# A change to a kernel

A Trainium2 kernel in Tile. Each change is traced through the code before it is run; then its result is given, and at the end why.

## The inputs

From the reference program:

~~~python
D_MODEL = 1024
BATCH = 1
SEQ = 512
DEPTH = 2
GRID_W = 64
CTX_LEN = 256
HEAD_DIM = 64
ROPE_BASE = 10000.0
EPS = 1e-6
NEG_INF = -1e30
Q_BLOCK = 128
MLA_HEADS = 8
MLA_NOPE = 64
MLA_ROPE = 32
MLA_V = 64
MLA_Q_RANK = 256
MLA_KV_RANK = 128
MLA_IN = MLA_Q_RANK + MLA_KV_RANK + MLA_ROPE
NA_HEADS = 8
NA_KR_MAX = 8
NA_KC = 16
NA_CB = 16
NA_KB = 2 * NA_KC
SWA_HEADS = 16
SWA_KV_HEADS = 2
SWA_WINDOW = 128
SWA_BLOCK = 128
D_FF = (-(-8 * D_MODEL // 3) + 255) // 256 * 256
EVEN_IN = MLA_IN + 3 * NA_HEADS * HEAD_DIM
EVEN_OUT = MLA_HEADS * MLA_V + NA_HEADS * HEAD_DIM
ODD_IN = (SWA_HEADS + 2 * SWA_KV_HEADS) * HEAD_DIM
ODD_OUT = SWA_HEADS * HEAD_DIM
N_EVEN = (DEPTH + 1) // 2
N_ODD = DEPTH // 2
kernel_name = 'hybrid_mla_natten_swa_dit'
_drawn_inputs = setup_inputs
def setup_inputs(seed: int = 0) -> dict:
    key = jax.random.key(seed)
    ks = jax.random.split(key, 20)
    nrm = jax.random.normal
    f32 = jnp.float32
    return {
        'x': nrm(ks[0], (BATCH, SEQ, D_MODEL), f32),
        'c': nrm(ks[1], (BATCH, D_MODEL), f32),
        'ctx': nrm(ks[2], (BATCH, CTX_LEN, D_MODEL), f32),
        'c_ctx': nrm(ks[3], (D_MODEL,), f32),
        'mod_w': nrm(ks[4], (DEPTH, D_MODEL, 6 * D_MODEL), f32) * (0.5 * D_MODEL ** -0.5),
        'mod_b': nrm(ks[5], (DEPTH, 6 * D_MODEL), f32) * 0.02,
        'even_w_in': nrm(ks[6], (N_EVEN, D_MODEL, EVEN_IN), f32) * D_MODEL ** -0.5,
        'mla_q_norm': 1.0 + 0.02 * nrm(ks[7], (N_EVEN, MLA_Q_RANK), f32),
        'mla_kv_norm': 1.0 + 0.02 * nrm(ks[8], (N_EVEN, MLA_KV_RANK), f32),
        'mla_w_q_up': nrm(ks[9], (N_EVEN, MLA_Q_RANK, MLA_HEADS * (MLA_NOPE + MLA_ROPE)), f32) * MLA_Q_RANK ** -0.5,
        'mla_w_uk': nrm(ks[10], (N_EVEN, MLA_HEADS, MLA_KV_RANK, MLA_NOPE), f32) * MLA_NOPE ** -0.5,
        'mla_w_uv': nrm(ks[11], (N_EVEN, MLA_HEADS, MLA_KV_RANK, MLA_V), f32) * MLA_KV_RANK ** -0.5,
        'na_rel_bias': 0.2 * nrm(ks[12], (N_EVEN, NA_HEADS, 2 * NA_KR_MAX - 1, 2 * NA_KC - 1), f32),
        'even_w_out': nrm(ks[13], (N_EVEN, EVEN_OUT, D_MODEL), f32) * EVEN_OUT ** -0.5,
        'odd_w_in': nrm(ks[14], (N_ODD, D_MODEL, ODD_IN), f32) * D_MODEL ** -0.5,
        'swa_sinks': nrm(ks[15], (N_ODD, SWA_HEADS), f32),
        'odd_w_out': nrm(ks[16], (N_ODD, ODD_OUT, D_MODEL), f32) * ODD_OUT ** -0.5,
        'ffn_w_gate_up': nrm(ks[17], (DEPTH, D_MODEL, 2 * D_FF), f32) * D_MODEL ** -0.5,
        'ffn_w_down': nrm(ks[18], (DEPTH, D_FF, D_MODEL), f32) * D_FF ** -0.5,
        'final_norm': 1.0 + 0.02 * nrm(ks[19], (D_MODEL,), f32),
    }
def setup_inputs(seed=0):
    import zlib
    import numpy as np
    out = dict(_drawn_inputs(seed))
    spreads = {}
    factors = {'mla_q_norm': 8.0,
     'mla_kv_norm': 8.0,
     'na_rel_bias': 8.0,
     'swa_sinks': 28.791,
     'final_norm': 8.108}
    for name, (base, spread) in spreads.items():
        noise = np.random.default_rng([zlib.crc32(name.encode()), seed]).standard_normal(out[name].shape)
        drawn = base * np.exp(spread * noise) if base else spread * noise
        out[name] = jnp.asarray(drawn.astype(out[name].dtype))
    for name, factor in factors.items():
        out[name] = (out[name] * factor).astype(out[name].dtype)
    return out
~~~

## The kernel

This version passes the check below.

~~~python
from collections import deque
from contextlib import ExitStack
import numpy as np
import concourse.bass as bass
from concourse import mybir
from concourse._compat import with_exitstack
F32 = mybir.dt.float32
F32R = mybir.dt.float32r
AF = mybir.ActivationFunctionType
ALU = mybir.AluOpType
AX = mybir.AxisListType
P = 128
D = 1024
KT = D // P
NL = 512
NX = 256
NT = NL + NX
GW = 64
CB = 16
NBLK = 4
EPS = 1e-6
BIG = -1e30
NFF = 22
CHUNKS = ((0, 6), (6, 6), (12, 5), (17, 5))
MLA_SCALE = 96.0 ** -0.5
LOWEST = -3.0e38
LATS = slice(0, NL)
CTXS = slice(NL, NT)
BUFS = dict(b=27, raw=4, st=12, wr=3, wh=3, wl=3, p=5, ph=4, pl=4, sm=12, nb=3)
PBUFS = dict(s=3, t=2, o=1, d=2)
LAG = 1
BG = ((0, 0.5, 1, 2, 0), 4, 2)
STEPS = ((3, 5, 4, 5), 2, 2)
HALVES = (slice(0, 256), slice(256, 512))
SWAP8 = [(i // 16) * 16 + (i % 16 + 8) % 16 for i in range(32)]
SWAP16 = [(i + 16) % 32 for i in range(32)]
def span(n):
    return max(0, n - 1), min(NBLK, n + 2)
@with_exitstack
def hybrid_kernel(ctx: ExitStack, tc, I, out):
    nc = tc.nc
    sb = ctx.enter_context(tc.tile_pool(name="sb", bufs=1))
    ps = ctx.enter_context(tc.tile_pool(name="ps", bufs=1, space=bass.MemoryType.PSUM))
    dr = ctx.enter_context(tc.tile_pool(name="dr", bufs=1, space=bass.MemoryType.DRAM))
    count = [0]
    def T(tag, shape, dt=F32):
        count[0] += 1
        return sb.tile(shape, dt, tag=tag, name=f"{tag}_{count[0]}", bufs=BUFS.get(tag, 1))
    def B(dt=F32, tag="b"):
        return T(tag, [P, NT], dt)
    def PS(tag):
        count[0] += 1
        return ps.tile([P, 512], F32, tag=tag, name=f"ps{tag}_{count[0]}", bufs=PBUFS[tag])
    ring = [0]
    def PG():
        ring[0] += 1
        return PS("stsdtsd"[ring[0] % 7])
    def dma(o, i):
        return nc.sync.dma_start(f(o), f(i))
    V, S, G, PE = nc.vector, nc.scalar, nc.gpsimd, nc.tensor
    def f(ap):
        return ap.bitcast(F32) if ap.dtype == F32R else ap
    def const(name, shape, dt=F32):
        t = T(name if dt is F32 else "nb", shape, F32)
        dma(t, I[name])
        if dt is F32:
            return t
        r = T(name + "_r", shape, dt)
        S.copy(r, t)
        return r
    cond = T("cond", [P, 2, D])
    for v in range(2):
        G.dma_start(cond[:, v, :], I["cond"][v].partition_broadcast(P))
    X = [B() for _ in range(KT)]
    for k in range(KT):
        dma(X[k][:, LATS], I["xc"][k, :, LATS])
    modb = const("modb", [P, 96])
    ident_r = const("ident", [P, P], F32R)
    ident = f(ident_r)
    eps = T("eps", [P, 1])
    V.memset(eps, EPS)
    ones = T("ones", [P, P])
    V.memset(ones, 1.0)
    zeros = T("zeros", [P, 1])
    G.memset(zeros, 0.0)
    for v in range(2):
        S.activation(cond[:, v, :], cond[:, v, :], AF.Silu)
    raw, MOD = {}, {}
    def mod_tile(l, comp, m, vecs):
        w = T("wr", [P, D])
        dma(w, I["mod_w"][l * 48 + comp * 8 + m])
        for v in vecs:
            if m == 0:
                raw[l, comp, v] = T("raw", [P, 8]), T(f"mod{l}{comp}{v}", [P, 8])
            r, t = (x[:, m : m + 1] for x in raw[l, comp, v])
            junk = T("pl", [P, D], mybir.dt.bfloat16)
            V.tensor_tensor_reduce(out=junk, in0=w, in1=cond[:, v, :], op0=ALU.mult, op1=ALU.add, scale=1.0, scalar=0.0,
                                   accum_out=r)
            at = l * 48 + comp * 8 + m
            V.scalar_tensor_tensor(t, r, 1.0 if comp in (1, 4) else 0.0, modb[:, at : at + 1],
                                   op0=ALU.add, op1=ALU.add)
            MOD[l, comp, v, m] = t
            yield
    def all_mods():
        for comp in (2, 4, 3, 5):
            for m in range(KT):
                yield from mod_tile(0, comp, m, (0, 1))
        for comp in (1, 0):
            for m in range(KT):
                yield from mod_tile(1, comp, m, (0, 1))
        for comp in (2, 4, 3, 5):
            for m in range(KT):
                yield from mod_tile(1, comp, m, (0,))
    mods = all_mods()
    def bg(n=1):
        for _ in range(n):
            next(mods, None)
    def need(l, comp):
        while (l, comp, 0 if l else 1, KT - 1) not in MOD:
            bg()
    def load_w(src, kt, m, eng=None):
        r = T("wr", [P, kt * m])
        dma(r, src)
        h = T("wh", [P, kt, m], F32R)
        hf = h.rearrange("p k m -> p (k m)")
        S.copy(hf, r)
        lo = T("wl", [P, kt, m], F32R)
        (eng or V).tensor_tensor(lo.rearrange("p k m -> p (k m)"), r, f(hf), op=ALU.subtract)
        return h, lo
    def mm3(outs, w, mov, first=True, last=True):
        wh, wl = w
        n = len(mov)
        for o, c in outs:
            for k, (mh, ml) in enumerate(mov):
                PE.matmul(o, wh[:, k], mh[:, c], start=first and k == 0, stop=False)
                PE.matmul(o, wh[:, k], ml[:, c], start=False, stop=False)
                PE.matmul(o, wl[:, k], mh[:, c], start=False, stop=last and k == n - 1)
    def banks(cols, get, rows=P):
        return [(get()[:rows, : c.stop - c.start], c) for c in cols]
    def PQ():
        return PS("d")
    outs = [0, None]
    def PO():
        outs[0] += 1
        return outs[1][:, HALVES[outs[0] % 2]]
    def split(src, eng=None, dst=None):
        p, n = src.shape
        h, lo = dst or (B(F32R), B(F32R))
        S.copy(h[:p, :n], src)
        (eng or V).tensor_tensor(lo[:p, :n], src, f(h[:p, :n]), op=ALU.subtract)
        return h, lo
    def rstd(srcs, nfeat, c, r, get=PQ, tag="p"):
        n = c.stop - c.start
        acc = B(tag=tag)
        S.activation(acc[:, :n], srcs[0][:, c], AF.Square)
        for s in srcs[1:]:
            t = B(tag=tag)
            S.activation(t[:, :n], s[:, c], AF.Square)
            V.tensor_tensor(acc[:, :n], acc[:, :n], t[:, :n], op=ALU.add)
        m, d = n // P, get()
        col, diag = T("sm", [P, 6, 2]), B(tag=tag)
        col = col.rearrange("p a b -> p (a b)")[:, :m]
        for i in range(m):
            PE.matmul(d[:, i : i + 1], acc[:, i * P : (i + 1) * P], ones[:, :1], start=True, stop=True)
        S.activation(col, d[:, :m], AF.Sqrt, bias=eps, scale=1.0 / nfeat)
        V.reciprocal(col, col)
        V.tensor_tensor(diag[:, :n].rearrange("p (a b) -> p a b", b=P), ident.unsqueeze(1).to_broadcast([P, m, P]),
                        col.unsqueeze(2).to_broadcast([P, m, P]), op=ALU.mult)
        for i in range(0, n, 512):
            w = min(512, n - i)
            d = get()
            PE.matmul(d[:, :w], ones, diag[:, i : i + w], start=True, stop=True)
            S.copy(r[:, c.start + i : c.start + i + w], d[:, :w])
    def modulate(dst, src, k, r, l, comp, v, c):
        t = B(tag="p")
        h, lo = dst
        sc, sh = MOD[l, comp + 1, v, k], MOD[l, comp, v, k]
        V.scalar_tensor_tensor(t[:, c], src[:, c], sc, r[:, c], op0=ALU.mult, op1=ALU.mult)
        S.activation(h[:, c], t[:, c], AF.Identity, bias=sh, scale=1.0)
        V.scalar_tensor_tensor(lo[:, c], t[:, c], sh, f(h[:, c]), op0=ALU.add, op1=ALU.subtract)
    def normed(src, l, comp, streams, get):
        r = B()
        res = [(B(F32R), B(F32R)) for _ in range(KT)]
        for c, v in streams:
            rstd(src, D, c, r, get)
            for k in range(KT):
                modulate(res[k], src[k], k, r, l, comp, v, c)
        return res
    def rope(dst, src, tabs, swap, scale=1.0, tag="b"):
        p = src.shape[0]
        x, y = B(tag=tag), B(tag=tag)
        S.activation(x[:p, LATS], src, AF.Copy, scale=scale)
        V.stream_shuffle(y[:p, LATS], x[:p, LATS], mask=swap)
        G.tensor_tensor(x[:p, LATS], x[:p, LATS], tabs[:p, 0, :], op=ALU.mult)
        G.tensor_tensor(y[:p, LATS], y[:p, LATS], tabs[:p, 1, :], op=ALU.mult)
        G.tensor_tensor(dst, x[:p, LATS], y[:p, LATS], op=ALU.add)
    def put_v(v, kt, src):
        n = src.shape[1]
        d = v[:, kt * P : (kt + n) * P].rearrange("p (t x) -> p t x", x=P)
        S.copy(d[:, :, :64], src)
        V.tensor_tensor(d[:, :, 64:], src, f(d[:, :, :64]), op=ALU.subtract)
    def finish_pair(po, dn, nq):
        rc, hl = T("sm", [P, 6, 2]), T("sm", [P, 6, 4], F32R)
        h, lo = (hl.rearrange("p q (s x) -> p q s x", x=2)[:, :nq, :, x] for x in range(2))
        V.reciprocal(rc[:, :nq], dn[:, :nq])
        V.tensor_copy(h, rc[:, :nq])
        V.tensor_tensor(lo, rc[:, :nq], f(h), op=ALU.subtract)
        rows = B(F32R, "p")
        for q0, n in ((0, 4), (4, 2))[: 1 if nq == 4 else 2]:
            c = slice(q0 * P, (q0 + n) * P)
            d = PS("t")
            for i in range(n):
                PE.matmul(d[:4, i * P : (i + 1) * P], hl[:, q0 + i, :], ident_r, start=True, stop=True)
            S.copy(rows[:4, c], d[:4, : n * P])
            d = PS("t")
            PE.matmul(d[:, : n * P], sel, rows[:4, c], start=True, stop=True)
            V.tensor_tensor(po[:, c], po[:, c], d[:, : n * P], op=ALU.mult)
    def turned(blocks):
        n = len(blocks) * P
        o = PS("t")
        for i, b in enumerate(blocks):
            PE.transpose(o[:, i * P : (i + 1) * P], b, ident)
        h, lo = T("ph", [P, 512], F32R), T("pl", [P, 512], F32R)
        S.copy(h[:, :n], o[:, :n])
        V.tensor_tensor(lo[:, :n], o[:, :n], f(h[:, :n]), op=ALU.subtract)
        return h, lo
    def weighted(o, v, ps_qk, qtiles):
        kts = sorted({kt for _, kt in ps_qk}, key=lambda kt: (kt < 4, kt))
        qtiles = list(qtiles)
        units, cur = [], []
        for kt in kts:
            qs = [q for q in qtiles if (q, kt) in ps_qk]
            if len(cur) + len(qs) > 4:
                units.append(cur)
                cur = []
            cur += [(kt, q) for q in qs]
        units.append(cur)
        for u in units:
            h, lo = turned([ps_qk[q, kt] for kt, q in u])
            i = 0
            while i < len(u):
                kt = u[i][0]
                n = sum(1 for x in u if x[0] == kt)
                c = slice((u[i][1] - qtiles[0]) * P, (u[i][1] - qtiles[0] + n) * P)
                w = v[:, kt * P : (kt + 1) * P]
                PE.matmul(o[:, c], w, h[:, i * P : (i + n) * P], start=kt == kts[0], stop=False)
                PE.matmul(o[:, c], w, lo[:, i * P : (i + n) * P], start=False, stop=kt == kts[-1])
                i += n
    def gather_out(side, o, dst):
        n = dst.shape[1]
        t = T("pl", [P, 512])
        a, b = 64 * side, 64 - 64 * side
        S.copy(t[a : a + 64, :n], o[b : b + 64, :n])
        V.tensor_tensor(dst[a : a + 64], o[a : a + 64, :n], t[a : a + 64, :n], op=ALU.add)
    def exps(p, c, nm, dn):
        S.activation(p[:, c], p[:, c], AF.Exp, bias=nm, scale=-1.0, accum_out=dn)
    def take(p, c, s, bias, start, nm):
        V.tensor_tensor_reduce(out=p[:, c], in0=s, in1=bias, op0=ALU.add, op1=ALU.min, scale=-1.0, scalar=start,
                               accum_out=nm)
    def latent_job(qs, side, scores, v, reach, bias, start, dn, mx, dst):
        sc = PS("s")
        for i, n in enumerate(qs):
            scores(sc[:, i * NX : (i + 1) * NX], n, CTXS)
        blocks = {}
        for i, n in enumerate(qs):
            a, z = reach(n)
            w = (z - a) * P
            s = PS("s")[:, :w]
            scores(s, n, slice(a * P, z * P))
            p = B(tag="p")
            take(p, slice(w, w + NX), sc[:, i * NX : (i + 1) * NX], zeros.to_broadcast([P, NX]), start, mx(n))
            take(p, slice(0, w), s, bias(n), mx(n), mx(n))
            exps(p, slice(0, w + NX), mx(n), dn(n))
            for j, kt in enumerate([*range(a, z), 4, 5]):
                blocks[n, kt] = p[:, j * P : (j + 1) * P]
        yield
        o = PO()
        weighted(o, v, blocks, qs)
        gather_out(side, o, dst)
    def context_job(side, scores, v, dn, mx, dst):
        sc = PS("s")
        p = B(tag="p")
        blocks = {}
        for i in range(2):
            c = slice(i * NX, (i + 1) * NX)
            scores(sc[:, c], 4 + i, CTXS)
            take(p, c, sc[:, c], zeros.to_broadcast([P, NX]), -LOWEST, mx(4 + i))
            exps(p, c, mx(4 + i), dn(4 + i))
            for j in range(2):
                blocks[i, 4 + j] = p[:, i * NX + j * P : i * NX + (j + 1) * P]
        yield
        o = PO()
        weighted(o, v, blocks, [0, 1])
        gather_out(side, o, dst)
    def head(side, scores, v, reach, bias, start, sums, mins, po, ctx_q, then=None):
        def dn(q):
            return sums[:, q, side : side + 1]
        def mx(q):
            return mins[:, q, side : side + 1]
        def last(job):
            yield from job
            if then:
                beside(then)
        if ctx_q:
            yield context_job(side, scores, v, dn, mx, po[:, CTXS])
        for half in range(2):
            qs = (2 * half, 2 * half + 1)
            job = latent_job(qs, side, scores, v, reach, bias, start, dn, mx, po[:, HALVES[half]])
            yield last(job) if half else job
    side_work = deque()
    def step(n=1):
        for _ in range(n):
            while side_work:
                try:
                    next(side_work[0])
                    break
                except StopIteration:
                    side_work.popleft()
    def drain(gen=None):
        while side_work and (gen is None or gen in side_work):
            step()
    rate, len_jobs = [(0, 0)], [1]
    def attend(jobs, lag=LAG):
        todo_j = deque()
        outs[1] = PS("o")
        for j in jobs:
            next(j)
            todo_j.append(j)
            n, units = rate[0]
            bg(int(len_jobs[0] * units) - int((len_jobs[0] - 1) * units))
            len_jobs[0] += 1
            step(n - n // 2)
            if len(todo_j) > lag:
                next(todo_j.popleft(), None)
            step(n // 2)
        for j in todo_j:
            next(j, None)
    def new_q():
        return [T("st", [P, NT], F32R) for _ in range(2)]
    def new_k():
        return [(T("st", [P, NT], F32R), T("st", [P, NT], F32R)) for _ in range(2)]
    def put_q(ts, scale):
        def use(src, c):
            for side, t in enumerate(ts):
                r, x = slice(64 * side, 64 * side + 64), slice(64 - 64 * side, 128 - 64 * side)
                if scale is None:
                    S.copy(t[r, c], src[r])
                    G.tensor_tensor(t[x, c], src[r], f(t[r, c]), op=ALU.subtract)
                    continue
                S.activation(t[r, c], src[r], AF.Copy, scale=scale)
                V.scalar_tensor_tensor(t[x, c], src[r], scale, f(t[r, c]), op0=ALU.mult, op1=ALU.subtract)
        return use
    def put_k(ks):
        def use(src, c):
            for side, (k1, k2) in enumerate(ks):
                r, x = slice(64 * side, 64 * side + 64), slice(64 - 64 * side, 128 - 64 * side)
                S.copy(k1[r, c], src[r])
                S.copy(k1[x, c], src[r])
                V.tensor_tensor(k2[r, c], src[r], f(k1[r, c]), op=ALU.subtract)
                V.tensor_tensor(k2[x, c], src[r], f(k1[r, c]), op=ALU.subtract)
        return use
    def put(t, rows=P, scale=1.0):
        def use(src, c):
            S.activation(t[:rows, c], src, AF.Copy, scale=scale)
        return use
    def stacked_scores(t1, ks):
        def scores(o, q, keys):
            x = t1[:, q * P : (q + 1) * P]
            PE.matmul(o, x, ks[0][:, keys], start=True, stop=False)
            PE.matmul(o, x, ks[1][:, keys], start=False, stop=True)
        return scores
    r = B()
    rstd(X, D, LATS, r, lambda: PS("t"))
    A = [(B(F32R), B(F32R)) for _ in range(KT)]
    def load_start(k):
        w = T("wr", [P, 768])
        dma(w, I["w_start"][k])
        return split(w, dst=(T("wh", [P, 768], F32R), T("wl", [P, 768], F32R)))
    def three(o, a, b, first, last):
        PE.matmul(o, a[0], b[0], start=first, stop=False)
        PE.matmul(o, a[0], b[1], start=False, stop=False)
        PE.matmul(o, a[1], b[0], start=False, stop=last)
    def start_products(k, c, ov, oqk):
        w = load_start(k)
        wv = [x[:, :512] for x in w]
        for i, o in enumerate(ov):
            tok = slice(c.start + i * P, c.start + (i + 1) * P)
            three(o, [x[:, tok] for x in A[k]], wv, k == 0, k == KT - 1)
        for i, o in enumerate(oqk):
            three(o, [x[:, 512 + i * P : 640 + i * P] for x in w], [x[:, c] for x in A[k]], k == 0, k == KT - 1)
    ov = [PS("s"), PS("s"), PS("s"), PS("t")]
    oqk = [PS("d"), PS("d")]
    for k in range(KT):
        for comp in (1, 0):
            for _ in mod_tile(0, comp, k, (0, 1)):
                pass
        dma(X[k][:, CTXS], I["xc"][k, :, CTXS])
        modulate(A[k], X[k], k, r, 0, 0, 0, LATS)
        start_products(k, LATS, ov, oqk)
    sel = const("sel", [4, P], F32R)
    rstd(X, D, CTXS, r, lambda: PS("t"))
    for k in range(KT):
        modulate(A[k], X[k], k, r, 0, 0, 1, CTXS)
    VN = [[B(F32R) for _ in range(2)] for _ in range(4)]
    def put_vs(vs, kt, o):
        for h in range(8):
            put_v(vs[h // 2][h % 2], kt, o[:, 64 * h : 64 * h + 64].unsqueeze(1))
    t1, ks = new_q(), new_k()
    put_q(t1, 0.125)(oqk[0], LATS)
    put_k(ks)(oqk[1], LATS)
    for t in range(4):
        put_vs(VN, t, ov[t])
    ov = [PS("s"), PS("s")]
    oqk = [PS("d")[:, :NX], PS("t")[:, :NX]]
    for k in range(KT):
        start_products(k, CTXS, ov, oqk)
    put_q(t1, 0.125)(oqk[0], CTXS)
    put_k(ks)(oqk[1], CTXS)
    for t in range(2):
        put_vs(VN, 4 + t, ov[t])
    def project(src, use, cols=(LATS, CTXS), m=P, every=2):
        w = load_w(src, KT, m)
        for c in cols:
            o, _ = banks([c], PQ, m)[0]
            for k in range(KT):
                mm3([(o, c)], (w[0][:, k : k + 1], w[1][:, k : k + 1]), A[k : k + 1], k == 0, k == KT - 1)
                if k % every == every - 1:
                    yield
            use(o, c)
    def beside(gen):
        side_work.append(gen)
        return gen
    def nb_tiles(h):
        ts = [T("nb", [P, 640]) for _ in range(2)]
        for i in range(2):
            dma(ts[i], I["nb"][h, i])
        cut = (slice(0, 256), slice(256, 640), slice(0, 384), slice(384, 640))
        return lambda n: ts[n // 2][:, cut[n]]
    def put_rope(t, tabs, swap, rows=P, scale=1.0, tag="b"):
        def use(src, c):
            if c is LATS:
                rope(t[:rows, c], src, tabs, swap, scale, tag)
            else:
                S.activation(t[:rows, c], src, AF.Copy, scale=scale)
        return use
    def gained(tiles, g0):
        r = B()
        rstd(tiles, P * len(tiles), slice(0, NT), r, tag="b")
        res = []
        for i, t in enumerate(tiles):
            V.scalar_tensor_tensor(t, t, gains[:, g0 + i : g0 + i + 1], r, op0=ALU.mult, op1=ALU.mult)
            res.append(split(t, G))
        return res
    rope0 = const("rope0", [P, 2, NL])
    gains = const("mla_gain", [P, 3])
    ON, lat_raw, kr = [], [], []
    sets = [(t1, ks)]
    def na_operands(p):
        sets.append((new_q(), new_k()))
        yield from project(I["w_in0"][p], put_q(sets[p][0], 0.125))
        yield from project(I["w_in0"][p + 4], put_k(sets[p][1]))
    def latent_raw(i):
        lat_raw.append(B())
        yield from project(I["w_in0"][8 + i], put(lat_raw[i]))
    def finish(po, sums, nq):
        finish_pair(po, sums, nq)
        yield
    def cut(w, a, m):
        return w[0][:, :, a : a + m], w[1][:, :, a : a + m]
    def up(w, mov, use):
        for c in (LATS, CTXS):
            o = banks([c], PQ)
            mm3(o, w, mov)
            use(*o[0])
            yield
    VM, KR, QR, KA, QA = [], [], [], [], []
    kn, qn, wu = [], [], {}
    ROPE, NOPE, USED = (slice(64, 96), slice(32, 64)), (slice(0, 64), slice(64, 128)), (slice(0, 96), slice(0, 128))
    def latent_key():
        kr.append(B())
        yield from project(I["w_kr"], put_rope(kr[0], rope0, SWAP8, 32, tag="p"), m=32)
    def latent_norms():
        wu["ckv"] = gained(lat_raw[2:], 2)
        yield
        wu["cq"] = gained(lat_raw[:2], 0)
        yield
    def mla_prepare():
        wu["kv"] = load_w(I["w_ukv"], 2, 512, G)
        w = load_w(I["w_qr"], 2, 256, G)
        wu["qn"] = load_w(I["w_qn"], 2, 512, G)
        KR.extend(split(kr[0][:32, :NT], G))
        VM.extend([B(F32R) for _ in range(2)] for _ in range(4))
        yield
        yield from pair_ups(0)
        for i in range(2):
            t = B()
            yield from up(cut(w, i * P, P), wu["cq"], put_rope(t, rope0, SWAP8, scale=MLA_SCALE))
            QR.append(split(t, G))
    def pair_ups(p):
        kn.append(B())
        qn.append(B())
        wk = wu["kv"]
        yield from up(cut((wk[0][:, 0:1], wk[1][:, 0:1]), p * P, P), wu["ckv"], put(kn[p]))
        yield from up(cut(wu["qn"], p * P, P), wu["cq"], put(qn[p], scale=MLA_SCALE))
        for t0, n in ((0, 4), (4, 2)):
            o = PQ()
            for i in range(n):
                tok = slice((t0 + i) * P, (t0 + i + 1) * P)
                three(o[:, i * P : (i + 1) * P], [x[:, tok] for x in wu["ckv"][0]],
                      [x[:, 1, p * P : (p + 1) * P] for x in wk], True, True)
            for s in range(2):
                put_v(VM[p][s], t0, o[:, : n * P].rearrange("p (t x) -> p t x", x=P)[:, :, 64 * s : 64 * s + 64])
            yield
    def na_jobs():
        for p in range(4):
            gs = [beside(na_operands(p + 1))] if p < 3 else []
            gs += [beside(latent_raw(i)) for i in ((), (0, 1), (2,), ())[p]]
            if p == 2:
                gs += [beside(latent_key())]
            if p == 3:
                beside(latent_norms())
                beside(mla_prepare())
            rate[0] = STEPS[0][p], BG[0][p]
            po = B()
            sums, mins = T("sm", [P, 6, 2]), T("sm", [P, 6, 2])
            for s in range(2):
                t1, ks = sets[p]
                yield from head(s, stacked_scores(t1[s], ks[s]), VN[p][s], span, nb_tiles(2 * p + s), -LOWEST, sums, mins,
                                po, True, finish(po, sums, 6) if s else None)
            for g in gs:
                drain(g)
            ON.append(po)
    attend(na_jobs())
    drain()
    KA += [[T("st", [P, NT], F32R) for _ in range(2)] for _ in range(2)]
    QA += [[[T("st", [P, NT], F32R) for _ in range(2)] for _ in range(2)] for _ in range(2)]
    for t in [*KA[1], *QA[1][0], *QA[1][1]]:
        S.copy(t[:32], zeros[:32].to_broadcast([32, NT]))
    for s in range(2):
        for i in range(2):
            S.copy(KA[s][i][ROPE[s]], f(KR[i][:32]))
    def latent_operands(h):
        p, s = divmod(h, 2)
        r, u = NOPE[s], USED[s]
        rr = slice(32 * (h % 4), 32 * (h % 4) + 32)
        (ka, kc), (qa, qb) = KA[s], QA[s][p % 2]
        for x, (hi, lo) in ((kn[p], (ka, kc)), (qn[p], (qa, qb))):
            S.copy(hi[r], x[r])
            G.tensor_tensor(lo[r], x[r], f(hi[r]), op=ALU.subtract)
        G.dma_start(qa[ROPE[s]], QR[h // 4][0][rr])
        G.dma_start(qb[ROPE[s]], QR[h // 4][1][rr])
        def scores(o, q, keys):
            q = slice(q * P, (q + 1) * P)
            PE.matmul(o, qa[u, q], ka[u, keys], start=True, stop=False)
            PE.matmul(o, qb[u, q], ka[u, keys], start=False, stop=False)
            PE.matmul(o, qa[u, q], kc[u, keys], start=False, stop=True)
        return scores
    OM, O = [], []
    def mla_jobs():
        rate[0] = STEPS[1], BG[0][4]
        ready = [latent_operands(0), latent_operands(1)]
        for h in range(8):
            p, s = divmod(h, 2)
            if s == 0:
                g = beside(pair_ups(p + 1)) if p < 3 else None
                po = B()
                sums, mins = T("sm", [P, 6, 2]), T("sm", [P, 6, 2])
            yield from head(s, ready[h], VM[p][s], lambda n: (0, 4), lambda n: zeros.to_broadcast([P, NL]), -LOWEST, sums,
                            mins, po, True, finish(po, sums, 6) if s else None)
            if s == 0 and g:
                drain(g)
            if h < 6:
                ready.append(latent_operands(h + 2))
            if h == 6:
                O.extend(split(o) for o in ON)
            if s == 1:
                OM.append(po)
    attend(mla_jobs())
    drain()
    need(0, 2)
    H = []
    for k in range(KT):
        t = B()
        dma(t, I["xc"][k])
        H.append(t)
    O += [split(o, dst=(B(F32R, "st"), B(F32R))) for o in OM]
    def add_residual(m, o, l, comp, v, c, dst=None):
        g = MOD[l, comp, v, m]
        if dst is None or v:
            V.scalar_tensor_tensor((dst or H[m])[:, c], o, g, H[m][:, c], op0=ALU.mult, op1=ALU.add)
            return
        d = dst[:, c].rearrange("p (r n c) -> p n r c", n=4, r=8)
        for n in range(NBLK):
            b = slice(n * P, (n + 1) * P)
            V.scalar_tensor_tensor(d[:, n], o[:, b].rearrange("p (r c) -> p r c", r=8), g,
                                   H[m][:, b].rearrange("p (r c) -> p r c", r=8), op0=ALU.mult, op1=ALU.add)
    def output(src, mov, l, comp, streams, dst=None):
        for c, v in streams:
            for m in range(KT):
                w = load_w(src(m), len(mov), P)
                o = banks([c], PG)
                mm3(o, w, mov)
                add_residual(m, o[0][0], l, comp, v, c, dst and dst[m])
                bg(BG[2])
    STREAMS0 = ((LATS, 0), (CTXS, 1))
    STREAMS1 = ((HALVES[0], 0), (HALVES[1], 0))
    output(lambda m: I["w_out0"][m], O, 0, 2, STREAMS0)
    def ffn(l, streams):
        need(l, 3)
        need(l, 4)
        a = normed(H, l, 3, streams, PG)
        wide = [c for c, _ in streams] if l == 0 else [LATS]
        for ci, (k0, kc) in enumerate(CHUNKS):
            hs = []
            for j in range(k0, k0 + kc):
                cols = [c for c, _ in streams] if j < 2 else wide
                s = B(tag="p")
                dst = [B(F32R, "st") for i in range(2)]
                og = banks(cols, PG)
                mm3(og, load_w(I["w_gu"][l, j, 0], KT, P), a)
                for o, c in og:
                    S.activation(s[:, c], o, AF.Silu)
                ou = banks(cols, PG)
                mm3(ou, load_w(I["w_gu"][l, j, 1], KT, P), a)
                for o, c in ou:
                    V.tensor_tensor(s[:, c], s[:, c], o, op=ALU.mult)
                    S.copy(dst[0][:, c], s[:, c])
                    V.tensor_tensor(dst[1][:, c], s[:, c], f(dst[0][:, c]), op=ALU.subtract)
                hs.append(dst)
                bg(BG[1])
            need(l, 5)
            src = lambda m: I["w_dn"][l, m, :, k0 * P : (k0 + kc) * P]
            if ci < len(CHUNKS) - 1:
                for m in range(KT):
                    o = banks(wide, PG)
                    mm3(o, load_w(src(m), kc, P), hs)
                    for i, (x, c) in enumerate(o):
                        add_residual(m, x, l, 5, i, c)
            else:
                new = [B() for _ in range(KT)] if l == 0 else None
                output(src, hs, l, 5, streams, new)
        return new
    H = ffn(0, STREAMS0)
    need(1, 0)
    need(1, 1)
    A = normed(H, 1, 0, STREAMS0, PG)
    parked = []
    for k in range(KT):
        t = dr.tile([P, NL], F32, name=f"parked{k}")
        dma(t, H[k][:, LATS])
        parked.append(t)
    rope1 = T("rope0", [P, 2, NL])
    dma(rope1, I["rope1"])
    mask = T("nb", [P, 384])
    dma(mask, I["swa_mask"])
    sink_bc = const("sink_bc", [P, 16])
    sink_neg = T("sink_neg", [P, 16])
    V.tensor_scalar(sink_neg, sink_bc, -1.0, None, op0=ALU.mult)
    k32, v32, KS = B(), B(), new_k()
    beside(project(I["w_in1"][8], put_rope(k32, rope1, SWAP16)))
    drain()
    put_k(KS)(k32, slice(0, NT))
    beside(project(I["w_in1"][9], put(v32)))
    drain()
    VS = [B(F32R), B(F32R)]
    for t in range(6):
        o = PS("t")
        PE.transpose(o[:, :P], v32[:, t * P : (t + 1) * P], ident)
        for s in range(2):
            put_v(VS[s], t, o[:, :P].rearrange("p (t x) -> p t x", x=P)[:, :, 64 * s : 64 * s + 64])
    def swa_bias(n):
        a, z = span(n)
        return mask[:, (a - n + 1) * P : (z - n + 1) * P]
    sets = {}
    def swa_queries(p):
        q, sets[p] = B(), new_q()
        yield from project(I["w_in1"][p], put_rope(q, rope1, SWAP16, scale=0.125), (LATS,))
        put_q(sets[p], None)(q[:, LATS], LATS)
    OS, O = [], []
    def swa_finish(p, po, sums, mins):
        extra = T("sm", [P, 4, 2])
        for s in range(2):
            S.activation(extra[:, :, s], mins[:, :4, s], AF.Exp, bias=sink_bc[:, 2 * p + s : 2 * p + s + 1], scale=1.0)
        V.tensor_tensor(sums[:, :4], sums[:, :4], extra, op=ALU.add)
        finish_pair(po, sums, 4)
        yield
    def swa_jobs():
        for p in range(8):
            kv = p // 4
            g = beside(swa_queries(p + 2)) if p < 6 else None
            po = B()
            sums, mins = T("sm", [P, 6, 2]), T("sm", [P, 6, 2])
            for s in range(2):
                h = 2 * p + s
                yield from head(s, stacked_scores(sets[p][s], KS[kv]), VS[kv], span, swa_bias, sink_neg[:, h : h + 1], sums,
                                mins, po, False, swa_finish(p, po, sums, mins) if s else None)
            if g:
                drain(g)
            OS.append(po)
    beside(swa_queries(0))
    beside(swa_queries(1))
    drain()
    rate[0] = STEPS[2], 0
    attend(swa_jobs())
    drain()
    need(1, 2)
    H = []
    for k in range(KT):
        t = B()
        dma(t[:, LATS], parked[k])
        H.append(t)
    O = [split(o[:, LATS], dst=(B(F32R, "st"), B(F32R))) for o in OS]
    output(lambda m: I["w_out1"][m], O, 1, 2, STREAMS1)
    ffn(1, STREAMS1)
    fn = const("final_norm", [P, 8])
    r = B()
    for c in HALVES:
        rstd(H, D, c, r, PG)
        for m in range(KT):
            o = B(tag="p")
            V.scalar_tensor_tensor(o[:, c], H[m][:, c], fn[:, m : m + 1], r[:, c], op0=ALU.mult, op1=ALU.mult)
            dma(out[m, :, c], o[:, c])
def _panels(w, m=P):
    k, n = w.shape
    return np.ascontiguousarray(w.reshape(k // P, P, n // m, m).transpose(2, 1, 0, 3)).reshape(n // m, P, -1)
def _rope_table(pos, half, rep):
    inv = (np.float32(10000.0) ** (-np.arange(0, half, 2, dtype=np.float32) / np.float32(half))).astype(np.float32)
    rows = []
    for x in pos:
        ang = inv[:, None] * x.astype(np.float32)[None, :]
        c, s = np.cos(ang), np.sin(ang)
        rows.append(np.stack([np.concatenate([c, c]), np.concatenate([-s, s])], axis=1))
    return np.ascontiguousarray(np.tile(np.concatenate(rows), (rep, 1, 1)).astype(np.float32))
def _arrange(a):
    t = np.arange(NL)
    n, rr, cc = t // 128, (t // CB) % 8, t % CB
    perm = rr * GW + n * CB + cc
    r = {}
    xc = np.concatenate([a["x"][0][perm], a["ctx"][0]], axis=0)
    r["xc"] = xc.T.reshape(KT, P, NT)
    r["cond"] = np.concatenate([a["c"], a["c_ctx"][None]], axis=0)
    r["mod_w"] = a["mod_w"].transpose(0, 2, 1).reshape(96, P, D)
    r["modb"] = a["mod_b"].reshape(96, P).T
    w = a["even_w_in"][0]
    mla, na = w[:, :416], w[:, 416:]
    r["w_in0"] = _panels(np.concatenate([na[:, :1024], mla[:, :384]], axis=1))
    r["w_kr"] = _panels(mla[:, 384:], 32)[0]
    r["w_start"] = np.concatenate([na[:, 1024:], na[:, :128], na[:, 512:640]], axis=1).reshape(KT, P, 768)
    qu = a["mla_w_q_up"][0].reshape(256, 8, 96)
    r["w_qn"] = _panels(qu[:, :, :64].reshape(256, 512), 512)[0]
    r["w_qr"] = _panels(qu[:, :, 64:].reshape(256, 256), 256)[0]
    uk = a["mla_w_uk"][0].transpose(1, 0, 2).reshape(P, 512)
    uv = a["mla_w_uv"][0].transpose(1, 0, 2).reshape(P, 512)
    r["w_ukv"] = np.concatenate([uk, uv], axis=1)
    r["mla_gain"] = np.concatenate([a["mla_q_norm"][0].reshape(2, P), a["mla_kv_norm"]], axis=0).T
    r["rope0"] = _rope_table((perm // GW, perm % GW), 16, 4)
    r["rope1"] = _rope_table((t // GW, t % GW), 32, 2)
    bias = np.pad(a["na_rel_bias"][0], ((0, 0), (0, 0), (0, 1)), constant_values=BIG)
    u = np.arange(P)
    ur, uc = u // CB, u % CB
    tiles = []
    for qb in range(NBLK):
        for kb in range(*span(qb)):
            qc, kc = qb * CB + uc[:, None], kb * CB + uc[None, :]
            start = np.clip(qc - 8, 0, GW - 16)
            ok = (kc >= start) & (kc < start + 16)
            tiles.append(bias[:, ur[None, :] - ur[:, None] + 7, np.where(ok, kc - qc + 15, 31)])
    r["nb"] = np.concatenate(tiles, axis=2).reshape(8, P, 2, 640).transpose(0, 2, 1, 3)
    r["w_out0"] = _panels(np.concatenate([a["even_w_out"][0][512:], a["even_w_out"][0][:512]], axis=0))
    gu = a["ffn_w_gate_up"].reshape(2, KT, P, 2, NFF, P)
    r["w_gu"] = gu.transpose(0, 4, 3, 2, 1, 5).reshape(2, NFF, 2, P, 1024)
    dn = a["ffn_w_down"].reshape(2, NFF, P, KT, P)
    r["w_dn"] = dn.transpose(0, 3, 2, 1, 4).reshape(2, KT, P, NFF * P)
    r["w_in1"] = _panels(a["odd_w_in"][0])
    r["w_out1"] = _panels(a["odd_w_out"][0])
    s = a["swa_sinks"][0]
    r["sink_bc"] = np.tile(s[None], (P, 1))
    d = u[:, None] - u[None, :]
    prev, nxt = np.where(d <= 0, 0, BIG), np.where(d >= 0, 0, BIG)
    r["swa_mask"] = np.concatenate([prev, 0 * d, nxt], axis=1)
    r["final_norm"] = a["final_norm"].reshape(8, P).T
    r["ident"] = np.eye(P)
    r["sel"] = (np.arange(4)[:, None] // 2 == u[None, :] // 64).astype(np.float32)
    return {k: np.ascontiguousarray(x, dtype=np.float32) for k, x in r.items()}
_INS = ['x', 'c', 'ctx', 'c_ctx', 'mod_w', 'mod_b', 'even_w_in', 'mla_q_norm', 'mla_kv_norm', 'mla_w_q_up',
        'mla_w_uk', 'mla_w_uv', 'na_rel_bias', 'even_w_out', 'odd_w_in', 'swa_sinks', 'odd_w_out',
        'ffn_w_gate_up', 'ffn_w_down', 'final_norm']
_OUTS = [((1, 512, 1024), 'float32')]
def kernel(**inputs):
    import numpy as _np
    import concourse.bacc as _bacc
    import concourse.tile as _tile
    from concourse import mybir as _mybir
    from concourse.bass_utils import run_bass_kernel_spmd as _run
    nc = _bacc.Bacc("TRN2", target_bir_lowering=False, num_devices=1)
    arrays, args = {}, {}
    for name, a in _arrange({n: _np.asarray(inputs[n]) for n in _INS}).items():
        arrays[f"in_{name}_dram"] = a
        args[name] = nc.dram_tensor(f"in_{name}_dram", a.shape, _mybir.dt.from_np(a.dtype), kind="ExternalInput").ap()
    out = nc.dram_tensor("out_0_dram", (KT, P, NL), F32, kind="ExternalOutput").ap()
    with _tile.TileContext(nc) as tc:
        hybrid_kernel(tc, args, out)
    r = _run(nc, [arrays], core_ids=[0])
    got = r.results[0]["out_0_dram"].reshape(D, NL)
    return _np.ascontiguousarray(got.T)[None]
~~~

## The check

Each version is built for the chip and then run in the instruction-level simulator with its race detector on. The run must end, and the outputs must be finite and agree with the reference within bounds. A version can fail by a data race, a semaphore race, a deadlock, NaN or inf, wrong values, a read of memory that it has not written, or a refusal by the build. The simulator fills memory that was never written with NaN and refuses most reads of bytes that still belong to an earlier tile. Tile gives a tile its slot at its first write; tiles of one tag take their slots in the order in which the code first writes them, while other ready work may be reordered; a deadlock over slots is found when the kernel is built.

## Change 1, to the kernel above

~~~diff
--- before.py
+++ after.py
@@ -29,7 +29,7 @@
 BUFS = dict(b=27, raw=4, st=12, wr=3, wh=3, wl=3, p=5, ph=4, pl=4, sm=12, nb=3)
 PBUFS = dict(s=3, t=2, o=1, d=2)
 LAG = 1
-BG = ((0, 0.5, 1, 2, 0), 4, 2)
+BG = ((0.5, 0.5, 1, 1, 0), 4, (2, 0), (0, 0))
 STEPS = ((3, 5, 4, 5), 2, 2)
 HALVES = (slice(0, 256), slice(256, 512))
 SWAP8 = [(i // 16) * 16 + (i % 16 + 8) % 16 for i in range(32)]
@@ -115,9 +115,10 @@
     def bg(n=1):
         for _ in range(n):
             next(mods, None)
-    def need(l, comp):
-        while (l, comp, 0 if l else 1, KT - 1) not in MOD:
+    def mod(*which):
+        while which not in MOD:
             bg()
+        return MOD[which]
     def load_w(src, kt, m, eng=None):
         r = T("wr", [P, kt * m])
         dma(r, src)
@@ -149,14 +150,16 @@
         S.copy(h[:p, :n], src)
         (eng or V).tensor_tensor(lo[:p, :n], src, f(h[:p, :n]), op=ALU.subtract)
         return h, lo
-    def rstd(srcs, nfeat, c, r, get=PQ, tag="p"):
+    def square_sum(acc, src, c, tag="p"):
         n = c.stop - c.start
-        acc = B(tag=tag)
-        S.activation(acc[:, :n], srcs[0][:, c], AF.Square)
-        for s in srcs[1:]:
-            t = B(tag=tag)
-            S.activation(t[:, :n], s[:, c], AF.Square)
-            V.tensor_tensor(acc[:, :n], acc[:, :n], t[:, :n], op=ALU.add)
+        t = B(tag=tag)
+        S.activation(t[:, :n], src[:, c], AF.Square)
+        if acc is None:
+            return t
+        V.tensor_tensor(acc[:, :n], acc[:, :n], t[:, :n], op=ALU.add)
+        return acc
+    def rstd(acc, nfeat, c, r, get=PQ, tag="p"):
+        n = c.stop - c.start
         m, d = n // P, get()
         col, diag = T("sm", [P, 6, 2]), B(tag=tag)
         col = col.rearrange("p a b -> p (a b)")[:, :m]
@@ -171,21 +174,37 @@
             d = get()
             PE.matmul(d[:, :w], ones, diag[:, i : i + w], start=True, stop=True)
             S.copy(r[:, c.start + i : c.start + i + w], d[:, :w])
+    def rms(srcs, c, r, get=PQ, tag="p"):
+        acc = None
+        for s in srcs:
+            acc = square_sum(acc, s, c, tag)
+        rstd(acc, P * len(srcs), c, r, get, tag)
     def modulate(dst, src, k, r, l, comp, v, c):
         t = B(tag="p")
         h, lo = dst
-        sc, sh = MOD[l, comp + 1, v, k], MOD[l, comp, v, k]
+        sc, sh = mod(l, comp + 1, v, k), mod(l, comp, v, k)
         V.scalar_tensor_tensor(t[:, c], src[:, c], sc, r[:, c], op0=ALU.mult, op1=ALU.mult)
         S.activation(h[:, c], t[:, c], AF.Identity, bias=sh, scale=1.0)
         V.scalar_tensor_tensor(lo[:, c], t[:, c], sh, f(h[:, c]), op0=ALU.add, op1=ALU.subtract)
-    def normed(src, l, comp, streams, get):
-        r = B()
-        res = [(B(F32R), B(F32R)) for _ in range(KT)]
-        for c, v in streams:
-            rstd(src, D, c, r, get)
+    class Norm:
+        def __init__(self, src, use):
+            self.src, self.use, self.acc, self.r = src, use, None, None
+        def add(self, k, c):
+            self.acc = square_sum(self.acc if k else None, self.src[k], c)
+        def rest(self, c, v):
+            self.r = self.r or B()
+            rstd(self.acc, D, c, self.r, PG)
+            yield
             for k in range(KT):
-                modulate(res[k], src[k], k, r, l, comp, v, c)
-        return res
+                self.use(k, self.r, c, v)
+                yield
+    def modulated(src, l, comp):
+        res = []
+        def use(k, r, c, v):
+            if k == len(res):
+                res.append((B(F32R), B(F32R)))
+            modulate(res[k], src[k], k, r, l, comp, v, c)
+        return Norm(src, use), res
     def rope(dst, src, tabs, swap, scale=1.0, tag="b"):
         p = src.shape[0]
         x, y = B(tag=tag), B(tag=tag)
@@ -370,7 +389,7 @@
             PE.matmul(o, x, ks[1][:, keys], start=False, stop=True)
         return scores
     r = B()
-    rstd(X, D, LATS, r, lambda: PS("t"))
+    rms(X, LATS, r, lambda: PS("t"))
     A = [(B(F32R), B(F32R)) for _ in range(KT)]
     def load_start(k):
         w = T("wr", [P, 768])
@@ -398,7 +417,7 @@
         modulate(A[k], X[k], k, r, 0, 0, 0, LATS)
         start_products(k, LATS, ov, oqk)
     sel = const("sel", [4, P], F32R)
-    rstd(X, D, CTXS, r, lambda: PS("t"))
+    rms(X, CTXS, r, lambda: PS("t"))
     for k in range(KT):
         modulate(A[k], X[k], k, r, 0, 0, 1, CTXS)
     VN = [[B(F32R) for _ in range(2)] for _ in range(4)]
@@ -445,7 +464,7 @@
         return use
     def gained(tiles, g0):
         r = B()
-        rstd(tiles, P * len(tiles), slice(0, NT), r, tag="b")
+        rms(tiles, slice(0, NT), r, tag="b")
         res = []
         for i, t in enumerate(tiles):
             V.scalar_tensor_tensor(t, t, gains[:, g0 + i : g0 + i + 1], r, op0=ALU.mult, op1=ALU.mult)
@@ -577,7 +596,6 @@
                 OM.append(po)
     attend(mla_jobs())
     drain()
-    need(0, 2)
     H = []
     for k in range(KT):
         t = B()
@@ -585,7 +603,7 @@
         H.append(t)
     O += [split(o, dst=(B(F32R, "st"), B(F32R))) for o in OM]
     def add_residual(m, o, l, comp, v, c, dst=None):
-        g = MOD[l, comp, v, m]
+        g = mod(l, comp, v, m)
         if dst is None or v:
             V.scalar_tensor_tensor((dst or H[m])[:, c], o, g, H[m][:, c], op0=ALU.mult, op1=ALU.add)
             return
@@ -594,21 +612,27 @@
             b = slice(n * P, (n + 1) * P)
             V.scalar_tensor_tensor(d[:, n], o[:, b].rearrange("p (r c) -> p r c", r=8), g,
                                    H[m][:, b].rearrange("p (r c) -> p r c", r=8), op0=ALU.mult, op1=ALU.add)
-    def output(src, mov, l, comp, streams, dst=None):
-        for c, v in streams:
+    def output(src, mov, l, comp, streams, norm, units, dst=None):
+        rest = iter(())
+        for i, (c, v) in enumerate(streams):
             for m in range(KT):
                 w = load_w(src(m), len(mov), P)
                 o = banks([c], PG)
                 mm3(o, w, mov)
                 add_residual(m, o[0][0], l, comp, v, c, dst and dst[m])
-                bg(BG[2])
+                norm.add(m, c)
+                next(rest, None)
+                bg(units[i])
+            for _ in rest:
+                pass
+            rest = norm.rest(c, v)
+        for _ in rest:
+            pass
     STREAMS0 = ((LATS, 0), (CTXS, 1))
     STREAMS1 = ((HALVES[0], 0), (HALVES[1], 0))
-    output(lambda m: I["w_out0"][m], O, 0, 2, STREAMS0)
-    def ffn(l, streams):
-        need(l, 3)
-        need(l, 4)
-        a = normed(H, l, 3, streams, PG)
+    norm, a = modulated(H, 0, 3)
+    output(lambda m: I["w_out0"][m], O, 0, 2, STREAMS0, norm, BG[2])
+    def ffn(l, a, streams, new, norm):
         wide = [c for c, _ in streams] if l == 0 else [LATS]
         for ci, (k0, kc) in enumerate(CHUNKS):
             hs = []
@@ -628,7 +652,6 @@
                     V.tensor_tensor(dst[1][:, c], s[:, c], f(dst[0][:, c]), op=ALU.subtract)
                 hs.append(dst)
                 bg(BG[1])
-            need(l, 5)
             src = lambda m: I["w_dn"][l, m, :, k0 * P : (k0 + kc) * P]
             if ci < len(CHUNKS) - 1:
                 for m in range(KT):
@@ -637,13 +660,13 @@
                     for i, (x, c) in enumerate(o):
                         add_residual(m, x, l, 5, i, c)
             else:
-                new = [B() for _ in range(KT)] if l == 0 else None
-                output(src, hs, l, 5, streams, new)
-        return new
-    H = ffn(0, STREAMS0)
-    need(1, 0)
-    need(1, 1)
-    A = normed(H, 1, 0, STREAMS0, PG)
+                while new is not None and len(new) < KT:
+                    new.append(B())
+                output(src, hs, l, 5, streams, norm, BG[3], new)
+    new = []
+    norm, A = modulated(new, 1, 0)
+    ffn(0, a, STREAMS0, new, norm)
+    H = new
     parked = []
     for k in range(KT):
         t = dr.tile([P, NL], F32, name=f"parked{k}")
@@ -703,23 +726,20 @@
     rate[0] = STEPS[2], 0
     attend(swa_jobs())
     drain()
-    need(1, 2)
     H = []
     for k in range(KT):
         t = B()
         dma(t[:, LATS], parked[k])
         H.append(t)
     O = [split(o[:, LATS], dst=(B(F32R, "st"), B(F32R))) for o in OS]
-    output(lambda m: I["w_out1"][m], O, 1, 2, STREAMS1)
-    ffn(1, STREAMS1)
+    norm, a = modulated(H, 1, 3)
+    output(lambda m: I["w_out1"][m], O, 1, 2, STREAMS1, norm, (0, 0))
+    def finished(m, r, c, v):
+        o = B(tag="p")
+        V.scalar_tensor_tensor(o[:, c], H[m][:, c], fn[:, m : m + 1], r[:, c], op0=ALU.mult, op1=ALU.mult)
+        dma(out[m, :, c], o[:, c])
     fn = const("final_norm", [P, 8])
-    r = B()
-    for c in HALVES:
-        rstd(H, D, c, r, PG)
-        for m in range(KT):
-            o = B(tag="p")
-            V.scalar_tensor_tensor(o[:, c], H[m][:, c], fn[:, m : m + 1], r[:, c], op0=ALU.mult, op1=ALU.mult)
-            dma(out[m, :, c], o[:, c])
+    ffn(1, a, STREAMS1, None, Norm(H, finished))
 def _panels(w, m=P):
     k, n = w.shape
     return np.ascontiguousarray(w.reshape(k // P, P, n // m, m).transpose(2, 1, 0, 3)).reshape(n // m, P, -1)
~~~

### Trace

1. The diff, hunk by hunk.
 - `BG` gets new rates and per-stream pairs. `need` becomes `mod`, which pulls the modulation generator until a key exists.
 - `rstd` splits into `square_sum` (one "p" or "b" tile per source), `rstd(acc, ...)` and `rms`.
 - `normed` becomes class `Norm` and `modulated`, with "b" tiles for r and for the result pairs, "p" for acc.
 - The three early callers switch to `rms`.
 - `need(0, 2)` goes, and `add_residual` uses `mod`.
 - `output` interleaves `norm.add`, `next(rest, None)` and `bg(units[i])`.
 - `ffn` receives `a`, `new` and `norm`. The list `new` is filled in the last chunk.
 - The final norm becomes `finished`, driven by a `Norm`.

2. `mod`: can it miss a key or loop for ever? `all_mods` gives layer 0 comps 2,4,3,5 for both vectors, then layer 1 comps 1,0 for both, then layer 1 comps 2,4,3,5 for vector 0. Layer 0 comps 1,0 are made in the start loop. STREAMS1 asks only for vector 0. `MOD[...] = t` is set before the `yield`, so the loop ends once the key is made. Every key used is in that list, so this closes.

3. `rms`: for the first source `square_sum(None, ...)` squares into a fresh tile, and later sources add into acc. `rstd` then reads `acc[:, :n]` with the same c. For LATS, n = 512 and four matmuls read four written blocks of 128. For `slice(0, NT)`, n = 768 and tag "b" matches the old behaviour. `P * len(srcs)` is 1024 for X and 256 or 128 for the latents, as before. This closes.

4. Late binding. `modulated(new, 1, 0)` takes the empty list before it is filled. `use` reads `src[k]` only when run, and the last chunk appends 8 tiles before `output`. `fn` is bound before `ffn(1, ...)`, so `finished` finds it. In `use`, `k == len(res)` is true for k = 0..7 in the first stream and false for every k in the second, where len is 8. One pair per k therefore serves both column ranges.

5. Slots of tag "b" (27) in the first `output`. H holds 8. O holds 8 from `split(o) for o in ON` and 4 from the OM lows, 12 in all. With r that makes 21. Result pairs start in stream 1: k = 0 at m = 1 up to k = 6 at m = 7. Pairs 0..2 bring the total to 27, so pair 3 needs a slot released by O, whose last reads are the m = 7 matmuls of CTXS. Can those matmuls depend on pair 3?
 - They need "wr", "wh", "wl" and a PSUM bank; the bank is freed by `add_residual`, which writes the already held H[m].
 - The blocked `modulate` calls keep "p" tiles: acc, t3, t4, t5 and the square for m = 7 make 5, and t6 comes after them.
 - No new "b" tile is written ahead of the O release by that chain, and other ready work may be scheduled past a blocked first write.
 No cycle appears.

6. "b" in the last chunk of layer 0. The tiles of `a` end with the last gate/up matmuls. At trip m of CTXS, H leaves about 8-m, new is 8, r is 1 and pairs are about 2m. The sum is about 17+m, which is at most 25 or so and fits. For the layer 1 `output`, H 8, O lows 8 and r 1 leave 10, so five pairs fit and the rest wait on O as in step 5. This closes too.

7. Which acc does the deferred `rstd` read? The lines are:
 `self.acc = square_sum(self.acc if k else None, self.src[k], c)`
 `rstd(self.acc, D, c, self.r, PG)` inside the generator `rest`
 `rest = norm.rest(c, v)` after a stream's m loop.
 A generator body does not run at the call; it runs at the first `next`.
 - Stream 0 (LATS): m = 0 makes acc A0 with columns 0..511 written, and m = 1..7 add into it. During these trips `rest` is the empty iterator.
 - After m = 7, `for _ in rest` does nothing and `rest = norm.rest(LATS, 0)` is created but not started. A0 has not been read.
 - Stream 1 (CTXS), m = 0: `norm.add(0, CTXS)` runs first. k is 0, so `square_sum(None, H[0], CTXS)` makes a new tile A1, n = 256, and writes `t[:, :256]` alone. `self.acc` is now A1.
 - Then `next(rest, None)` starts the body with c = LATS but `self.acc` = A1.

8. Does anything save A0 before that? `rest` takes only c and v, and `Norm` has the single field `acc`. No line between `rest = norm.rest(c, v)` and `norm.add(m, c)` advances the generator. The suspicion stands.

9. Consequence in `rstd` with c = LATS: n = 512, m = 4. The loop `PE.matmul(d[:, i : i + 1], acc[:, i * P : (i + 1) * P], ones[:, :1], ...)` reads columns 0:128, 128:256, 256:384 and 384:512 of A1. Only 0:256 were written under A1. Columns 256:512 of that [128, 768] "p" slot were never written by A1; they are NaN or belong to an earlier "p" tile such as a softmax block, squares or diag. For this matmul operand the simulator refuses bytes that still belong to an earlier tile. This is reached on every schedule, since the operand is fixed when the code is traced.

10. The other streams. The second generator runs after the loop with the complete CTXS acc, so it is sound. The layer 0 last chunk repeats the LATS/CTXS fault. In layer 1, both halves have n = 256, so the first half's factor comes from one feature tile's squares of the other half: finite and wrong, and never reached because step 9 comes first.

11. Legality. The new calls use the same engines and operand kinds as before: ScalarE squares, VectorE adds, and matmuls into PSUM. The Trainium skill's page "PSUM — Partial Sum Buffer" bounds a matmul output by one 2 KiB bank, and `d[:, :w]` with w at most 512 stays inside it.

12. Weighing. Slot pressure gives no cycle, and keys and late names close. The certain fault is the lazy start of `rest` after `self.acc` has been replaced, which makes the first LATS norm read 256 columns that its acc tile never received. The forecast is a refused read of unwritten or foreign bytes, ahead of the wrong values it would also cause.

Verdict before the run: it reads memory that it has not written, or goes out of bounds (chance of passing: 3 in 100).

### Result

The version read memory that it had not written, or went out of bounds.

~~~text
RuntimeError: Attempt to read data for sbuf tensor p_1182_5094 (id: 852) accessed memory that's potentially conflicting with
  - p_1146_4918 (line 48, id: 820)
~~~

## Trying a fix

Steps 7 to 9 found it: the refused read of `p_1182_5094` (id 852) is likely A1's unwritten columns, still held by `p_1146_4918` (id 820, line 48). Each generator must receive its own stream's accumulator at creation; that mends every `output` call while keeping the interleaving.

~~~diff
--- before.py
+++ after.py
@@ -192,7 +192,7 @@
         def add(self, k, c):
             self.acc = square_sum(self.acc if k else None, self.src[k], c)
-        def rest(self, c, v):
+        def rest(self, c, v, acc):
             self.r = self.r or B()
-            rstd(self.acc, D, c, self.r, PG)
+            rstd(acc, D, c, self.r, PG)
             yield
             for k in range(KT):
@@ -626,5 +626,5 @@
             for _ in rest:
                 pass
-            rest = norm.rest(c, v)
+            rest = norm.rest(c, v, norm.acc)
         for _ in rest:
             pass
~~~

The argument is evaluated when the generator is created, so the first stream's `rstd` reads the accumulator with that stream's columns, in both layers. The first accumulator now overlaps the second: that is two of five "p" slots. Later the second accumulator, three blocked modulate tiles and one square make five, and the CTXS matmuls that release O need none. "b" is unchanged. A hidden second fault remains possible, but slots and values otherwise close. Chance of passing: 90 in 100.

The patched version passed the check.

The pass confirms that each delayed `rstd` now reads its own stream's accumulator, in all four `output` calls, and that the longer life of the first accumulator brings no slot deadlock. It was not run on a chip. The patch cures the fault: extents and values are both right. It adds no wait of its own and gives up neither the interleaving nor any other part of the change.

## Why change 1 failed

Python evaluates call arguments at the call and runs a generator's body only from its first `next` on; the refusal comes from the checker. Before the change, `normed` called `rstd` directly, and its `acc` was a local that no later stream could rebind. A chip would be harmed (not run): by the code, even columns 0 to 255 hold squares of one context feature tile, not the latent sum over eight.

The trace in hindsight. The forecast was right. Step 7 decided it by placing `norm.add(0, CTXS)` before the generator's first `next`; step 8 ruled out a saved copy, and step 9 gave the extent. The recounts hold: 8 + 12 + 1 = 21 "b" slots and 27 after three pairs in step 5, and 27 - 17 = 10 in step 6. Step 9 left open NaN or foreign bytes; the message settles foreign ones. The wrong first-half factor that step 10 names for layer 1 has the same cause, and the patched version does not have it. The failing version had already been built, and the patched version's pass answers the slot doubts of steps 5 and 6 with the first accumulator living longer as well.

To carry over. When work is turned into a generator that runs beside later work, check which fields and outer names its body reads at each `next` and whether the other work has rebound them by then. Compare the columns it reads with those written in the tile it actually finds; equal extents, as in layer 1, do not show that it is the right tile.
